# A change to a kernel

A Trainium2 kernel in raw Bass. Each change is traced through the code before it is run; then its result is given, and at the end why.

## The inputs

From the reference program:

~~~python
D_MODEL = 1024
BATCH = 1
SEQ = 256
DEPTH = 2
CHUNK = 64
Q_BLOCK = 128
HEAD_DIM = 64
SB_HEADS = 4
MLA_HEADS = 8
MLA_Q_RANK = 256
MLA_KV_RANK = 128
MLA_NOPE = 64
MLA_ROPE = 32
MLA_V = 64
ROPE_THETA = 10000.0
CK_HEADS = 4
CK_LEFT_CHUNKS = 8
REL_CLIP = 128
D_SB = SB_HEADS * HEAD_DIM
D_MLA = MLA_HEADS * MLA_V
D_CK = CK_HEADS * HEAD_DIM
D_MIX = D_SB + D_MLA + D_CK
IN_SIZES = (D_SB, D_SB, D_SB, MLA_Q_RANK, MLA_KV_RANK, MLA_ROPE, D_CK, D_CK, D_CK)
IN_COLS = sum(IN_SIZES)
IN_SPLITS = tuple(int(v) for v in np.cumsum(IN_SIZES)[:-1])
GROUP_SPLITS = (D_SB, D_SB + D_MLA)
D_FF = 2816
N_EXPERTS = 8
TOP_K = 2
N_DENSE = (DEPTH + 1) // 2
N_MOE = DEPTH // 2
EPS = 1e-6
NEG = -1e30
DEPTH_2 = 1
SSD_EXPAND = 2
D_INNER = SSD_EXPAND * D_MODEL
SSD_HEAD_DIM = 64
SSD_HEADS = D_INNER // SSD_HEAD_DIM
SSD_GROUPS = 8
D_STATE = 128
SSD_CONV = 4
SSD_CHUNK = 128
SSD_CONV_DIM = D_INNER + 2 * SSD_GROUPS * D_STATE
SSD_NORM_GROUP = D_INNER // SSD_GROUPS
ATTN_BLOCK = 128
def setup_inputs(seed=0):
    out = dict(first_inputs(seed))
    for name, value in second_inputs(seed + 1).items():
        if name != "x":
            out[name + "_2"] = value
    return out
def setup_inputs(seed=0):
    import zlib
    import numpy as np
    out = dict(_drawn_inputs(seed))
    spreads = {}
    factors = {'mla_q_norm': 2.801,
     'mla_q_qknorm': 3.122,
     'ck_q_qknorm': 3.772,
     'ck_k_qknorm': 3.929,
     'ssd_conv_b_2': 4.431,
     'q_norm_g_2': 8.0,
     'k_norm_g_2': 8.0,
     'ffn_conv_b_2': 4.606}
    for name, (base, spread) in spreads.items():
        noise = np.random.default_rng([zlib.crc32(name.encode()), seed]).standard_normal(out[name].shape)
        drawn = base * np.exp(spread * noise) if base else spread * noise
        out[name] = __import__('jax').numpy.asarray(drawn.astype(out[name].dtype))
    for name, factor in factors.items():
        out[name] = (out[name] * factor).astype(out[name].dtype)
    return out
~~~

## The kernel

This version passes the check below. Parts that the changes do not touch are left out, as marked.

~~~python
from contextlib import ExitStack, contextmanager
import numpy as np
import concourse.bass as bass
from concourse import mybir
F32 = mybir.dt.float32
FR = mybir.dt.float32r
I32 = mybir.dt.int32
ALU = mybir.AluOpType
ACT = mybir.ActivationFunctionType
AX = mybir.AxisListType
T, D, FF, NE = 256, 1024, 2816, 8
KT = D // 128
FT = FF // 128
# ... lines 14 to 16 left out
NS = 4
# ... lines 18 to 37 left out
        (key, name, idx, [(k, n0, 512) for k in range(FT - 4, FT)]) for n0 in (0, 512)]
# ... lines 39 to 98 left out
    off, at = [], 0
    for _, _, _, blocks in p:
# ... lines 101 to 104 left out
COLS = {}
def _cols():
    at = 0
# ... lines 108 to 142 left out
class Signal:
    def __init__(self, sem, again):
        self.sem, self.n, self.at, self.named, self.again = sem, 0, {}, set(), again
    def up(self, key=None, by=1):
# ... lines 147 to 153 left out
        assert key not in self.named, key
        self.named.add(key)
        self.at[key] = self.n
class Unit:
    def __init__(self, K, e, done, own):
        self.K, self.e, self.done, self.own, self.held, self.q, self.free = K, e, done, own, {}, 0, []
    def wait_ge(self, signal, *keys):
        for key in keys:
            value = key if isinstance(key, int) else signal.at[key] if self.K.counted else 0
            if value > self.held.get(id(signal), 0):
                self.held[id(signal)] = value
                if self.e is not None:
                    self.e.wait_ge(signal.sem, value)
class Tensor(Unit):
    def __init__(self, K, e):
        super().__init__(K, e, K.pe, [K.pe])
        self.free = [[] for _ in range(8)]
    def take(self, b):
        for signal, key in self.free[b]:
            self.wait_ge(signal, key)
    def given(self, b, *when):
        self.free[b] = when
    def mm(self, out, lhsT, rhs, start, stop, done=None):
        inc = done is not None and self.done.up(done if done is not True else None)
        if self.e is not None:
            i = self.e.matmul(out, lhsT, rhs, start=start, stop=stop, skip_group_check=True)
            if inc:
                i.then_inc(self.done.sem, inc)
    def mm3(self, out, l, r, start, stop, done=None):
# ... lines 183 to 187 left out
        for _ in range(n):
            self.mm(self.K.ps[b][:, 0:256], self.K.cst("ones"), self.K.cstt[:, 0:256], True, True)
    def tr(self, out, in_, done=None):
        n = in_.shape[0]
        inc = done is not None and self.done.up(done)
        if self.e is not None:
            i = self.e.transpose(out, in_, self.K.cst("ident")[0:n, 0:n])
            if inc:
                i.then_inc(self.done.sem, inc)
    def chunk(self):
# ... lines 198 to 203 left out
        cols = blocks[0][2] * len(blocks)
        return q, self.K.whi[:, q % NS, 0:cols], self.K.wlo[:, q % NS, 0:cols], blocks
class Vector(Unit):
    def __init__(self, K, e):
        super().__init__(K, e, K.dve, [K.dve, K.lo])
    def last(self):
        self.wait_ge(self.done, self.done.n)
    def ts(self, out, in0, s1, s2, op0, op1=None, key=None, own=True):
        if own:
            self.last()
        inc = self.done.up(key)
        if self.e is not None:
            i = self.e.tensor_scalar(out, in0, s1, None, op0) if op1 is None else self.e.tensor_scalar(out, in0, s1, s2, op0, op1)
            i.then_inc(self.done.sem, inc)
    def tt(self, out, a, b, op, key=None, own=True):
        if own:
            self.last()
        inc = self.done.up(key)
        if self.e is not None:
            self.e.tensor_tensor(out, a, b, op).then_inc(self.done.sem, inc)
    def stt(self, out, a, s, b, op0, op1, key=None, own=True):
        if own:
            self.last()
        inc = self.done.up(key)
        if self.e is not None:
            self.e.scalar_tensor_tensor(out=out, in0=a, scalar=s, in1=b, op0=op0, op1=op1).then_inc(self.done.sem, inc)
    def red(self, out, a, op, key=None, own=True, negate=False):
        if own:
            self.last()
        inc = self.done.up(key)
        if self.e is not None:
            self.e.tensor_reduce(out, a, AX.X, op, negate=negate).then_inc(self.done.sem, inc)
    def copy(self, out, a, key=None, own=True):
        if own:
            self.last()
        inc = self.done.up(key)
        if self.e is not None:
            self.e.tensor_copy(out, a).then_inc(self.done.sem, inc)
    def recip(self, out, a, key=None, own=True):
# ... lines 243 to 245 left out
        if self.e is not None:
            self.e.reciprocal(out, a).then_inc(self.done.sem, inc)
    def scan(self, out, a, key=None, own=True):
# ... lines 249 to 251 left out
        if self.e is not None:
            self.e.tensor_tensor_scan(out, a, a, 0.0, ALU.add, ALU.bypass).then_inc(self.done.sem, inc)
    def split_to(self, n):
        K = self.K
        while self.q < n:
            q = self.q
            self.q += 1
            m, blocks, at = K.chunks[q]
            for a in K.acc_before.get(q, ()):
                accumulate(K, self, a)
            if q in K.keep_before:
                dve_keep(K, self, K.keep_before[q])
            cols = blocks[0][2] * len(blocks)
            self.wait_ge(K.hi, q + 1)
            inc = K.lo.up()
            if self.e is not None:
                src, hi = K.ring[:, m % RING, at:at + cols], K.whi[:, q % NS, 0:cols]
                i = self.e.tensor_tensor(K.wlo[:, q % NS, 0:cols], src, hi.bitcast(F32), ALU.subtract)
                i.then_inc(K.lo.sem, inc)
    def rstd(self, y, ms, n, root, key=None, at=0, inverse=False):
        t = self.K.r_t[:, 0:n]
        self.wait_ge(self.K.act, root)
        first = self.K.sd[:, at:at + n] if inverse else y
# ... lines 275 to 278 left out
        self.stt(y, t, 1.5, first, ALU.add, ALU.mult, key=key)
class Scalar(Unit):
    def __init__(self, K, e):
        super().__init__(K, e, K.act, [K.act, K.hi])
    def last(self):
        self.wait_ge(self.done, self.done.n)
    def act(self, out, a, fn, key=None, own=True, scale=1.0, bias=0.0, accum=None):
        if own:
            self.last()
        inc = self.done.up(key)
        if self.e is not None:
            if fn == ACT.Copy:
                i = self.e.activation(out, a, fn, scale=scale)
            elif accum is None:
                i = self.e.activation(out, a, fn, scale=scale, bias=bias)
            else:
                i = self.e.activation(out, a, fn, scale=scale, bias=bias, accum_out=accum)
            i.then_inc(self.done.sem, inc)
    def split_to(self, n, fence=None):
        K = self.K
        while self.q < n:
            q = self.q
            self.q += 1
            m, blocks, at = K.chunks[q]
            cols = blocks[0][2] * len(blocks)
            self.wait_ge(K.full[m % RING], 16 * (m // RING + 1))
            if q >= NS:
                self.wait_ge(K.pe, ("w", q - NS if fence is None else earlier(q, fence, NS)))
            inc = K.hi.up()
            if self.e is not None:
                i = self.e.activation(K.whi[:, q % NS, 0:cols], K.ring[:, m % RING, at:at + cols], ACT.Copy)
                i.then_inc(K.hi.sem, inc)
def act_logs_ahead(K, a):
    if a.e is not None:
        a.e.preload_act_table_set("natural_log_exp_and_others")
def act_inverse_roots(K, a, n, key, at=0):
    sd = K.sd[:, at:at + n]
    a.act(sd, K.ssq[:, at:at + n], ACT.Ln, bias=K.col("eps"))
# ... lines 317 to 322 stand in the diff
        self.m = 0
    def load_to(self, n, fence=None):
        K = self.K
        while self.m < n:
# ... lines 327 to 332 left out
            if self.e is not None:
                index = K.slots[m]
                cols = sum(n for _, _, n in K.plan[index][3])
                off = K.off[index]
                src = K.wstream[off * 128:(off + cols) * 128].rearrange("(p c) -> p c", p=128)
                self.e.dma_start(K.ring[:, m % RING, 0:cols], src).then_inc(full.sem, inc)
def earlier(m, fence, ring):
    return fence - 1 - (fence - 1 - m) % ring
def when_few(K, x, body, first, then):
# ... lines 342 to 346 left out
        K.over = (head, [s.n for s in x.own], x.q)
# ... lines 348 to 353 left out
    with x.e.If(v <= 128):
        first()
        assert head == [s.n for s in x.own]
        for s, n, m in zip(x.own, head, tail):
            x.e.wait_ge(s.sem, n)
            x.e.sem_inc(s.sem, m - n)
# ... lines 360 to 362 left out
        after, ended = x.q, [s.n for s in x.own]
    with x.e.Else():
        K.again = True
# ... lines 366 to 372 left out
        K.again = False
    x.held = held
def when_over(K, x, body, first=None, then=None):
# ... lines 376 to 389 left out
    else:
# ... lines 391 to 398 left out
        with x.e.Else():
# ... lines 400 to 405 left out
            for s, n, m in zip(x.own, head, tail):
                if m > n:
                    x.e.wait_ge(s.sem, n)
                    x.e.sem_inc(s.sem, m - n)
# ... lines 410 to 415 left out
    out, parts, k = [], [], 0
# ... lines 417 to 429 left out
def accumulate(K, v, m, rows=(0, 1)):
    _, _, idx, blocks = K.plan[K.slots[m]]
# ... lines 432 to 437 left out
        key = ("acc", m) if j == len(blocks) - 1 else None
# ... lines 439 to 454 left out
        for half, b in enumerate((6, 7)):
# ... lines 456 to 464 left out
def dve_keep(K, v, n):
    layer, g = SUMMED[n]
    v.wait_ge(K.pe, ("accsum", n))
    if n in GATES:
        v.wait_ge(K.s_gates, 16 * GATES.index(n) + 16)
        for half in range(2):
            cols = slice(512 * half, 512 * half + 512)
# ... lines 472 to 474 left out
def act_gate_bias(K, a, n):
    at = GATES.index(n)
    if at:
        a.wait_ge(K.dve, ("keep", GATES[at - 1]))
    if a.e is not None:
        a.e.dma_start(K.gate1, K.gates_d[0, D * at:D * at + D].partition_broadcast(128)).then_inc(K.s_gates.sem, 16)
def pe_start(K, pe):
    def idle(n):
        for _ in range(n):
# ... lines 484 to 510 left out
    for n, dst in enumerate((K.sin, K.cos)):
# ... lines 512 to 561 left out
def act_root_ahead(K, a, fn=ACT.Sqrt):
# ... lines 563 to 581 left out
    v.stt(rs, t, 1.5, rs, ALU.add, ALU.mult, key=(s, "rs"))
# ... lines 583 to 588 left out
def pe_norm_t(K, pe, s, halves=((0, 8),), way=None):
    banks = TURNED.get(s, (4, 5, 6, 7))
    for p, (j0, j1) in enumerate(halves):
        if p:
            pe.idle(SPARE[s], 2)
        for i in range(2):
            pe.wait_ge(K.dve, after_rows(s, p if len(halves) > 1 else 1, i, way))
# ... lines 596 to 610 left out
def ready(K, pe, s):
    def block(k):
# ... lines 613 to 615 left out
def pe_turn(K, pe, s, src, nblk, last, by=None, banks=(4, 5, 6, 7), np_=128, first=0):
# ... lines 617 to 625 left out
def turned(K, j, banks=(4, 5, 6, 7), np_=128):
    b = banks[(j // 2) % len(banks)]
    return K.ps[b][0:np_, 256 * (j % 2):256 * (j % 2) + 256]
def act_gained(K, a, s, hi, nblk, gain, banks=(4, 5, 6, 7), first=0):
# ... lines 630 to 632 left out
def dve_gained(K, v, s, hi, lo, nblk, gain, banks=(4, 5, 6, 7), first=0):
# ... lines 634 to 648 left out
    stage, parts = BETWEEN.get(s, (None, {}))
    if j in parts:
        x.split_to(K.parts[stage][0] + parts[j])
def act_mod_t(K, a, s, shift=None):
# ... lines 653 to 664 left out
def dve_mod_t(K, v, s, scale, shift=None, first=0, last=KT):
    def low(j):
        v.wait_ge(K.act, (s, "hi", j))
        src, hi = K.rtmp4[:, j % 4, :], K.hT[:, j, :].bitcast(F32)
# ... lines 669 to 683 left out
def pe_rows(K, pe, key, lhs, kt, banks=(0, 1, 2, 3), by=(("dve", 0), ("dve", 1)), block=None, at_part=None):
    at = 0
    for n0, n, parts in groups(K, key, kt):
# ... lines 687 to 705 left out
def row_groups(K, x, key, kt, banks=(0, 1, 2, 3)):
    at = 0
    for n0, n, parts in groups(K, key, kt):
# ... lines 709 to 735 left out
    parts = K.parts[key]
# ... lines 737 to 777 left out
def pe_broadcast(K, pe, s, banks, halves=(0, 1)):
    for half in halves:
# ... lines 780 to 790 left out
    for half in range(2):
# ... lines 792 to 795 left out
    for signal in (K.pe, K.act, K.dve):
# ... lines 797 to 803 left out
    last = {}
# ... lines 805 to 812 left out
    sb = jobs(4, kind="sb", which=None, c0=0, q=heads64(K.sbq), k=heads64(K.sbk),
              v=lambda h, kb: K.proj[:, kb, SBV + 64 * h:SBV + 64 * h + 64])
# ... lines 815 to 829 left out
    pair = (2 * (x % 2), 2 * (x % 2) + 1)
# ... lines 831 to 859 left out
    for g, dst, src in turned_weights(K, x, job):
# ... lines 861 to 866 left out
    for g, dst, src in turned_weights(K, x, job):
# ... lines 868 to 875 left out
    for g, _, _ in turned_weights(K, x, job):
# ... lines 877 to 883 left out
def dve_values(K, v, s, x, job, weight=None):
    i, h0, n, which = job["i"], job["h0"], job["n"], job["which"]
    src = K.ps[6][:, 0:n * 64].rearrange("p (h d) -> p h d", h=n)
# ... lines 887 to 890 left out
        v.copy(d, src, key=(s, x, "o"), own=False)
# ... lines 892 to 900 left out
        v.tt(d, src, rden.unsqueeze(2).to_broadcast([128, n, 64]), ALU.mult, key=(s, x, "o"))
def dve_softmax(K, v, s, x, job):
    i, h0, n, S, which = job["i"], job["h0"], job["n"], job["S"], job["which"]
# ... lines 904 to 908 left out
        src = K.ps[2 * (x % 2) + j][:, 0:n // 2 * S].rearrange("p (h s) -> p h s", h=n // 2)
# ... lines 910 to 912 left out
    i, h0, n, which = job["i"], job["h0"], job["n"], job["which"]
# ... lines 914 to 923 left out
    z, _, _ = stick(K, job)
# ... lines 925 to 927 left out
        src = K.ps[2 * (x % 2) + j][:, 0:n // 2 * S].rearrange("p (h s) -> p h s", h=n // 2)
# ... lines 929 to 932 left out
        z, t, _ = stick(K, js[x])
        a.act(t, z, ACT.Abs, key=(s, x, "abs"), own=False)
    for x in SB:
        z, t, _ = stick(K, js[x])
# ... lines 937 to 939 left out
        z, t, _ = stick(K, js[x])
        a.wait_ge(K.act, (s, x, "small"))
        a.act(t, t, ACT.Ln, bias=1.0, key=(s, x, "ln"), own=False)
def act_stick(K, a, s, x, job):
    z, _, _ = stick(K, job)
    a.wait_ge(K.dve, (s, x, "log"))
    a.act(z, z, ACT.Exp, key=(s, x, "p"))
# ... lines 947 to 953 left out
    v.tt(z, z, r, ALU.subtract, key=(s, x, "log"))
# ... lines 955 to 959 left out
def act_head_roots(K, a, s, m, n, between=None):
# ... lines 961 to 964 left out
def act_head_norms(K, a, s, vs, n, d, between=None):
# ... lines 966 to 974 left out
def dve_head_scaled(K, v, s, vs, n, d, between=None):
# ... lines 976 to 984 left out
def dve_head_norms(K, v, s, vs, n, d, between=None):
# ... lines 986 to 997 left out
        v.tt(b, x2, sin, ALU.mult, own=False)
        v.tt(c, x2, cos, ALU.mult, own=False)
        v.tt(d, x1, sin, ALU.mult, own=False)
        v.tt(x1, a, b, ALU.subtract)
        v.tt(x2, c, d, ALU.add, own=False, key=s if h0 + m == n else None)
def columns(K, key, kt, banks):
    for n, (n0, w, parts) in enumerate(groups(K, key, kt)):
        at = 2 * n % len(banks)
# ... lines 1006 to 1074 left out
def act_turned(K, a, s, dst, nblk, np_=128, gain=None, banks=(4, 5, 6, 7)):
# ... lines 1076 to 1081 left out
def dve_turned(K, v, s, dst, nblk, gain, np_=128, banks=(4, 5, 6, 7)):
# ... lines 1083 to 1085 left out
def act_mixer(K, a, l):
    s = f"m{l}"
    js = mixer_jobs(K)
    first = K.parts[f"inA{l}"][0]
    def ahead(n):
        a.split_to(first + n)
    def take(key, dst, kt, banks, then=None):
# ... lines 1093 to 1101 left out
    if a.e is not None:
        a.e.dma_start(K.bias, K.bias_d[:, l, :, :]).then_inc(K.s_bias.sem, 16)
# ... lines 1104 to 1189 left out
    first = K.parts[f"inA{l}"][0]
    def ahead(n):
        v.split_to(first + n)
    def take(key, dst, kt, banks, then=None):
# ... lines 1194 to 1204 left out
    done = [0]
# ... lines 1206 to 1289 left out
def pe_gate_up(K, pe, s, key, lhs, tiles, at_part=None, block=None):
    for c, (n0, n, _) in enumerate(groups(K, key + "g", KT)):
        for which in range(2):
            use = ((0, 1), (2, 3))[c % 2][which:which + 1] if tiles == 1 else (2 * which, 2 * which + 1)
            for b in use:
                pe.take(b)
            k = 0
            while k < KT:
                if at_part is not None:
                    at_part(pe.q - K.parts[key + "g"][0])
                q, hi, lo, blocks = pe.chunk()
                for j in range(len(blocks)):
                    o = slice(j * n, j * n + n)
                    if block is not None and c == which == 0:
                        block(k)
                    for i, b in enumerate(use):
                        pe.mm3(K.ps[b][:, 0:n], lhs(k, i), (hi[:, o], lo[:, o]), k == 0, k == KT - 1,
                               done=("w", q) if i == tiles - 1 and j == len(blocks) - 1 else None)
                    k += 1
            for i, b in enumerate(use):
                pe.given(b, (K.dve, (s, "h", c, i)) if which else (K.act, (s, "sil", c, i)))
            if which == 0 and c:
                pe_turn_hidden(K, pe, s, c - 1, n=512, tiles=tiles)
    K.pe.here((s, "up"))
def next_bank(K, name):
    K.bank[name] = 4 + K.turns % 2
# ... lines 1316 to 1327 left out
    src = K.ps[K.bank.get((s, "ht", c, i), 4)][:, 0:n].rearrange("p (q t) -> p q t", t=128)
    return src, *(h[:, 4 * c:4 * c + n // 128, 128 * i:128 * i + 128] for h in hf)
def act_turn_hidden(K, a, s, hf, c, n, tiles, before):
    for i in range(tiles):
        src, hi, _ = hidden(K, s, hf, c, n, i)
# ... lines 1333 to 1335 left out
        a.act(hi, src, ACT.Copy, key=(s, "hhi", c, i), own=False)
def dve_turn_hidden(K, v, s, hf, c, n, tiles):
    for i in range(tiles):
        src, hi, lo = hidden(K, s, hf, c, n, i)
        v.wait_ge(K.act, (s, "hhi", c, i))
        v.tt(lo, src, hi.bitcast(F32), ALU.subtract, key=(s, "hlo", c, i), own=False)
def act_gate_up(K, a, s, key, tiles, hf, before=None, at_part=None, at=0):
    for c, (n0, n, parts) in enumerate(groups(K, key + "g", KT)):
# ... lines 1344 to 1354 left out
        last = groups(K, key + "u", KT)[c][2][-1]
        a.split_to(min(last + 1 + NS, K.fence(last)))
def dve_gate_up(K, v, s, key, tiles, hf, at_part=None, at=0):
    wide = FF // 512 - 1
    for c, (n0, n, parts) in enumerate(groups(K, key + "g", KT)):
# ... lines 1360 to 1362 left out
        if c:
            dve_turn_hidden(K, v, s, hf, c - 1, 512, tiles)
        last = groups(K, key + "u", KT)[c][2][-1]
        v.split_to(min(last + NS + (c < wide if tiles == 1 else n == 512), K.fence(last)))
        for i in range(tiles):
            b = 2 * (c % 2) + 1 if tiles == 1 else 2 + i
            v.wait_ge(K.act, (s, "sil", c, i))
            v.wait_ge(K.pe, ("w", last))
# ... lines 1371 to 1377 stand in the diff
        if at_part is not None:
            at_part(d)
        pe.wait_ge(K.dve, turned_by(max(k for k, _, _ in K.chunks[q][1])))
        q, hi, lo, blocks = pe.chunk()
        last = d == len(K.parts[key]) - 1
        order = [(j, i) for j in range(len(blocks)) for i in range(tiles)]
        if last:
            order.sort(key=lambda ji: ji[1])
        for j, i in order:
            k, n0, _ = blocks[j]
            o = slice(j * 512, j * 512 + 512)
            end = i == tiles - 1 and j == len(blocks) - 1
            done = ("w", q) if end else (s, "first tile") if last and j == len(blocks) - 1 else None
            pe.mm3(K.ps[banks[2 * i + n0 // 512]][:, :], lhs(k, i), (hi[:, o], lo[:, o]), k == 0, k == FT - 1, done=done)
# ... lines 1392 to 1398 stand in the diff
    pe_gate_up(K, pe, "ff", "ffn", hrows(K), 2, block=ready(K, pe, "nf0"))
    pe_down(K, pe, "ff", "ffnd", lambda k, i: pair(K.hf, k, i), 2, (0, 1, 2, 3), lambda k: ("ff", "hlo", k // 4, 1),
            at_part=lambda d: pe_turn_hidden(K, pe, "ff", 5, 256, 2) if d == 4 else None)
def act_dense(K, a):
    act_gate_bias(K, a, 3)
    act_gate_up(K, a, "ff", "ffn", 2, K.hf, at_part=lambda: act_gate_bias(K, a, 6), at=3)
    parts = K.parts["ffnd"]
# ... lines 1406 to 1410 left out
    parts = K.parts["ffnd"]
# ... lines 1412 to 1415 left out
def dve_down(K, v, s, parts, gate, norm, bank=0):
    v.split_to(min(parts[-1] + NS - 1, K.fence(parts[-1])))
    for half in range(2):
# ... lines 1419 to 1436 left out
def pe_routing(K, pe):
    def back(j):
        for part, src in enumerate((K.hT, K.hTl)):
# ... lines 1440 to 1448 left out
    block = ready(K, pe, "nf1")
# ... lines 1450 to 1476 left out
    for half in range(2):
# ... lines 1478 to 1489 left out
    a.act(ex, ex, ACT.Exp, key="ex")
    act_broadcast(K, a, "g3", (6, 7))
def dve_routing(K, v):
    lg, one, two, t, r = (K.route(n) for n in ("lg", "one", "two", "t", "r"))
    gat, rank = (K.route(n) for n in ("gat", "rank"))
    m1, m2, ix = (K.rt[:, 128 + 2 * q:130 + 2 * q] for q in range(3))
    w1, w2, ex = (K.rt[:, 134 + 2 * q:136 + 2 * q] for q in range(3))
    v.wait_ge(K.pe, "logits")
    v.copy(lg, K.ps[0][:, 256:272].rearrange("p (i e) -> p i e", i=2), key="logits")
    eidx = K.cst("eidx").unsqueeze(1).to_broadcast([128, 2, 8])
# ... lines 1500 to 1511 left out
    v.tt(ex, m2, m1, ALU.subtract, key="ex")
# ... lines 1513 to 1526 left out
    v.tt(gat, gat, t, ALU.add, key="gates")
def dve_place(K, v, g, e, n, par, tile, free):
    rank = K.route("rank")
    if free is not None:
        v.wait_ge(K.pe, free)
    iota = K.cst("iota").unsqueeze(1).to_broadcast([128, n, 128])
    v.last()
    for i in range(2):
        dst = K.P[:, par, i, 0:128 * n].rearrange("p (u t) -> p u t", u=n)
        v.stt(dst, iota, float(128 * tile + 1), rank[:, i, e:e + n].unsqueeze(2).to_broadcast([128, n, 128]), ALU.add, ALU.is_equal,
              key=(g, "place") if i else None, own=False)
# ... lines 1538 to 1550 left out
    src = K.ps[K.bank.get((g, "pick", 2 * p + part), 4)][:, 0:256 * n].rearrange("p (j u t) -> p j u t", j=2, u=n)
    return src, K.xg[part][:, 0:n, 2 * p:2 * p + 2, :].rearrange("p u j t -> p j u t")
def act_pick(K, a, g, n, p0, p1):
    for p in range(p0, p1):
        src, dst = picked(K, g, n, 0, p)
        a.wait_ge(K.pe, (g, "pick", 2 * p))
        a.act(dst, src, ACT.Copy, key=(g, "hi", p), own=False)
def dve_pick(K, v, g, n, p0, p1):
    for p in range(p0, p1):
        src, dst = picked(K, g, n, 1, p)
        v.wait_ge(K.pe, (g, "pick", 2 * p + 1))
        v.copy(dst, src, key=(g, "lo", p), own=False)
def pe_turn_place(K, pe, s, par, u):
    b = next_bank(K, (s, "place"))
    pe.take(b)
    for i in range(2):
        pe.tr(K.ps[b][:, 128 * i:128 * i + 128], K.P[:, par, i, 128 * u:128 * u + 128].bitcast(F32), done=(s, "turned") if i else None)
    pe.given(b, (K.act, (s, "PT")))
def act_place(K, a, s, before):
    a.wait_ge(K.pe, (s, "turned"))
# ... lines 1571 to 1625 stand in the diff
    s, u, g, last = moe_marks(e, over)
    key = f"moe{e}" + "x" * over
# ... lines 1628 to 1654 stand in the diff
    act_turn_hidden(K, a, s, K.hf1, 5, 256, 1, None)
    if picks_next(e, over):
        for d in (7, 9):
# ... lines 1658 to 1664 stand in the diff
    key = f"moe{e}" + "x" * over
# ... lines 1666 to 1688 stand in the diff
    v.split_to(min(parts[-1] + 1 + NS, K.fence(parts[-1])))
def pe_moe(K, pe):
    pe_routing(K, pe)
    pe.wait_ge(K.act, ("rows", 1, 1, 1))
    pe_pick(K, pe, ("g", 0), 2, 0, 0, 8)
# ... lines 1694 to 1700 stand in the diff
        s, u, g, last = moe_marks(e, True)
# ... lines 1702 to 1708 stand in the diff
def act_moe(K, a):
    act_routing(K, a)
    for e in range(NE):
        act_expert(K, a, e)
    a.wait_ge(K.dve, "most")
    def over(e):
# ... lines 1715 to 1717 left out
    def squares(way):
        by = ("x", 7) if way else ("e", 7)
# ... lines 1720 to 1725 left out
    when_over(K, a, lambda: [over(e) for e in range(NE)], then=squares)
def dve_moe(K, v):
    dve_routing(K, v)
    for e in range(NE):
        dve_expert(K, v, e)
    v.last()
    def end():
# ... lines 1733 to 1750 stand in the diff
        v.split_to(K.parts["xbc"][0] + 2)
        dve_mod_t(K, v, "n1", K.col("n1", 0, 8))
    when_few(K, v, lambda: [over(e) for e in range(NE)], end, norm)
def pe_cols(K, pe, key, n_blocks, last, block, banks=(0, 1, 2, 3), at_block=None):
    def product(part, j, k):
        q, hi, lo, _ = part
# ... lines 1757 to 1810 left out
def pe_halves(K, pe, key, u0, u1, banks):
    for u in range(u0, u1):
        pair = banks[u // 2]
# ... lines 1814 to 1841 left out
ROWS_AT = {8: ("X", 0, 0), 10: ("X", 1, 0), 12: ("X", 0, 4), 14: ("X", 1, 4), 16: ("X", 0, 8), 18: ("X", 1, 8), 20: ("X", 0, 12), 22: ("X", 1, 12),
# ... lines 1843 to 1845 left out
def pe_ssd(K, pe):
    a_, X, Brow, ET, st, xbc = K.dts[:, 1], K.X, K.Brow, K.ET, K.st, K.xbc
    def at_block(j):
        if j in ROWS_AT:
            kind, i, q0 = ROWS_AT[j]
# ... lines 1851 to 1931 left out
def act_ssd(K, a):
# ... lines 1933 to 1936 left out
    for j in range(33):
# ... lines 1938 to 1942 left out
        if j in ROWS_AT:
            kind, i, q0 = ROWS_AT[j]
# ... lines 1945 to 2046 left out
def pe_gated(K, pe):
# ... lines 2048 to 2052 left out
    def block(k):
# ... lines 2054 to 2184 left out
def dve_windows(K, v):
# ... lines 2186 to 2190 left out
    for x in range(STEPS):
        key, u0, u1, _ = beside(x)
# ... lines 2193 to 2267 left out
def act_second_ffn(K, a):
    def high(j):
        a.wait_ge(K.dve, ("f2", "prod", j))
# ... lines 2271 to 2383 left out
def sync_program(K, sp):
    def load(signal, *pairs):
        for dst, src in pairs:
            if sp.e is not None:
                sp.e.dma_start(dst, src).then_inc(signal.sem, 16)
# ... lines 2389 to 2408 left out
    if sp.e is not None:
        sp.e.dma_start(out[:, :, 0:512], K.x[:, :, 0:512]).then_inc(K.s_out.sem, 16)
    for i in range(2):
        sp.wait_ge(K.dve, ("f2", "y", i, 1))
        if sp.e is not None:
            sp.e.dma_start(out[:, i, 512:1024], K.x[:, i, 512:1024]).then_inc(K.s_out.sem, 16)
    sp.wait_ge(K.s_out, 48)
class Kernel:
# ... lines 2417 to 2422 stand in the diff
        self.hi, self.lo = signal("high_split"), signal("low_split")
        self.full = [signal(f"ring_full{r}") for r in range(RING)]
# ... lines 2425 to 2430 stand in the diff
        self.off, _ = offsets(whole_plan())
        self.off = self.off[EARLY_SLOTS:]
        self.order_weights()
        self.memory()
    def order_weights(self):
        first = [n for n, p in enumerate(self.plan) if p[0] == "xbc"][0]
        of = lambda e: [n for n, p in enumerate(self.plan) if p[0] in (f"moe{e}g", f"moe{e}u", f"moe{e}d")]
# ... lines 2438 to 2446 left out
        for m, index in enumerate(self.slots):
            key, _, _, blocks = self.plan[index]
# ... lines 2449 to 2475 left out
    def sb(self, name, shape, dt=F32):
        return self.ctx.enter_context(self.nc.sbuf_tensor(name, shape, dt))
    def cst(self, name):
        a, n = CST[name]
        return self.cstt[:, a:a + n]
    def col(self, name, j=0, n=1):
        a, _ = COLS[name]
# ... lines 2483 to 2486 left out
    def route(self, name):
        q = ("lg", "one", "two", "t", "r", "sel", "gat", "rank").index(name)
        return self.rt[:, 16 * q:16 * q + 16].rearrange("p (i e) -> p i e", i=2)
    def memory(self):
# ... lines 2491 to 2502 left out
        with ExitStack() as c:
            stick = c.enter_context(nc.sbuf_tensor("stick", [128, 2048], F32))
# ... lines 2505 to 2543 left out
        with ExitStack() as c:
            K.hf = [c.enter_context(nc.sbuf_tensor(n, [128, FT, T], FR)) for n in ("hf", "hfl")]
            M = c.enter_context(nc.sbuf_tensor("ffn_w", [128, 5376], F32))
        with ExitStack() as c:
            K.xg = [c.enter_context(nc.sbuf_tensor(n, [128, 2, KT, 128], FR)) for n in ("xg", "xgl")]
            K.hf1 = [c.enter_context(nc.sbuf_tensor(n, [128, FT, 128], FR)) for n in ("hf1", "hf1l")]
# ... lines 2550 to 2556 stand in the diff
        with ExitStack() as c:
            K.att_w = c.enter_context(nc.sbuf_tensor("att_w", [128, 4096], F32))
        K.hT = sb("hT", [128, KT, T], FR)
        K.hTl = sb("hTl", [128, KT, T], FR)
        two = lambda w: w.rearrange("p (i n) -> p i n", i=2)
        K.proj = two(W[:, 0:3904])
# ... lines 2563 to 2566 left out
        K.mq, K.kf = two(W[:, 12096:13632]), two(W[:, 13632:15168])
        K.sums = two(W[:, 12096:14144])
        K.stick = [(K.rtmp, K.gate[:, 0:512], K.gate[:, 512:1024]), (W[:, 15168:16192], stick[:, 0:1024], stick[:, 1024:2048])]
        K.bias = W[:, 16192:17216].rearrange("p (h s) -> p h s", h=4)
# ... lines 2571 to 2577 stand in the diff
        K.X = two(B[:, 0:4096])
        K.Brow = B[:, 4096:5120]
        K.ET = [w.rearrange("p (h i t) -> p h i t", h=4, i=2) for w in (B[:, 5120:6144], aux[:, 512:1536])]
        K.four = B[:, 5120:5376].rearrange("p (i n) -> p i n", i=2)
# ... lines 2582 to 2594 left out
def build(nc, args):
    with ExitStack() as ctx:
        K = Kernel(nc, ctx, args)
        K.begin(False)
        sync_program(K, Sync(K, None))
# ... lines 2600 to 2605 stand in the diff
        def _(e):
            sync_program(K, Sync(K, e))
        @block.tensor
        def _(e):
            tensor_program(K, Tensor(K, e))
        @block.vector
        def _(e):
            vector_program(K, Vector(K, e))
# ... lines 2614 to 2619 stand in the diff
    out = np.empty(total * 128, np.float32)
    for (key, name, idx, blocks), o in zip(p, off):
        w = inputs[name][idx]
# ... lines 2623 to 2687 left out
~~~

## The check

Each version is built for the chip and then run in the instruction-level simulator with its race detector on. The run must end, and the outputs must be finite and agree with the reference within bounds. A version can fail by a data race, a semaphore race, a deadlock, NaN or inf, wrong values, a read of memory that it has not written, or a refusal by the build. The simulator fills memory that was never written with NaN and refuses most reads of bytes that still belong to an earlier tile.

## Change 1, to the kernel above

~~~diff
--- before.py
+++ after.py
@@ -317,6 +317,9 @@
     a.act(sd, sd, ACT.Exp, scale=-0.5, key=key)
 def act_roots(K, a, n, key, at=0):
     a.act(K.sd[:, at:at + n], K.ssq[:, at:at + n], ACT.Sqrt, bias=K.col("eps"), key=key)
+class Pool(Unit):
+    def __init__(self, K, e):
+        super().__init__(K, e, None, [])
 class Sync(Unit):
     def __init__(self, K, e):
         super().__init__(K, e, K.sp, K.full)
@@ -1371,7 +1374,7 @@
             if c >= 2:
                 v.wait_ge(K.pe, (s, "ht", c - 2, i))
             v.tt(K.hrow[tiles][:, c % 2, i, 0:n], K.ps[b][:, 0:n], K.sil[tiles][:, c % 2, i, 0:n], ALU.mult, key=(s, "h", c, i), own=False)
-def pe_down(K, pe, s, key, lhs, tiles, banks, turned_by, at_part=None):
+def pe_down(K, pe, s, key, lhs, tiles, banks, turned_by, at_part=None, by="dve"):
     for b in banks:
         pe.take(b)
     for d, q in enumerate(K.parts[key]):
@@ -1392,7 +1395,7 @@
     K.pe.here((s, "down"))
     for i in range(tiles):
         for half in range(2):
-            pe.given(banks[2 * i + half], (K.dve, (s, "y", i, half)))
+            pe.given(banks[2 * i + half], (K.act if by == "act" else K.dve, (s, "y", i, half)))
 def pair(hf, k, i=0):
     return tuple(h[:, k, 128 * i:128 * i + 128] for h in hf)
 def pe_dense(K, pe):
@@ -1571,55 +1574,81 @@
     if before is not None:
         a.wait_ge(K.pe, (before, "prod", 3))
     a.act(K.PT[:, :], K.ps[K.bank.get((s, "place"), 4)][:, 0:256], ACT.Copy, key=(s, "PT"), own=False)
-def pe_product(K, pe, s, n, split):
+def pe_product(K, pe, s, n):
     i, half = n // 2, n % 2
     b = next_bank(K, (s, "prod", n))
     pe.take(b)
     pe.wait_ge(K.act, (s, "PT"))
     pe.wait_ge(K.dve, (s, "y", 0, half))
     PT, cols = K.PT[:, 128 * i:128 * i + 128], slice(512 * half, 512 * half + 512)
-    if split:
-        pe.mm(K.ps[b][:, :], PT, K.ys[:, 0, cols], True, False)
-        pe.mm(K.ps[b][:, :], PT, K.ys[:, 1, cols], False, True, done=(s, "prod", n))
-    else:
-        pe.mm(K.ps[b][:, :], PT.bitcast(F32), K.y[:, cols], True, True, done=(s, "prod", n))
+    pe.mm(K.ps[b][:, :], PT.bitcast(F32), K.y[:, cols], True, True, done=(s, "prod", n))
     pe.given(b, (K.dve, (s, "add", n)))
-def dve_add(K, v, s, e, n, split):
+def dve_add(K, v, s, e, n):
     i, half = n // 2, n % 2
     cols = slice(512 * half, 512 * half + 512)
     src, gate = K.ps[K.bank.get((s, "prod", n), 4)][:, :], K.route("gat")[:, i, e:e + 1]
     v.wait_ge(K.pe, (s, "prod", n))
-    if split and e == 0:
-        v.wait_ge(K.dve, "gates")
-        v.ts(K.experts[:, i, cols], src, gate, None, ALU.mult, key=(s, "add", n), own=False)
-    else:
-        dst = (K.experts if split else K.x)[:, i, cols]
-        v.stt(dst, src, gate, dst, ALU.mult, ALU.add, key=(s, "add", n), own=n == 0)
+    dst = K.x[:, i, cols]
+    v.stt(dst, src, gate, dst, ALU.mult, ALU.add, key=(s, "add", n), own=n == 0)
 def dve_fold(K, v, n, step):
     i, half = n // 2, n % 2
     cols = slice(512 * half, 512 * half + 512)
-    v.wait_ge(K.act, ("g3", "gate", half))
+    one, two = (K.chosen[:, c, i, cols] for c in range(2))
     if step == 0:
-        v.tt(K.experts[:, i, cols], K.experts[:, i, cols], K.gate[:, cols], ALU.mult)
+        v.wait_ge(K.s_gathered[i], 32)
+        v.ts(one, one, K.share[:, 0, i:i + 1], None, ALU.mult)
+    elif step == 1:
+        v.stt(one, two, K.share[:, 1, i:i + 1], one, ALU.mult, ALU.add)
+    elif step == 2:
+        v.wait_ge(K.act, ("g3", "gate", half))
+        v.tt(one, one, K.gate[:, cols], ALU.mult)
     else:
-        v.tt(K.x[:, i, cols], K.x[:, i, cols], K.experts[:, i, cols], ALU.add)
-def act_finish(K, a, s, parts):
+        v.tt(K.x[:, i, cols], K.x[:, i, cols], one, ALU.add)
+def dve_slots(K, v):
+    one, two, t, r, rank = (K.route(n) for n in ("one", "two", "t", "r", "rank"))
+    w1, w2 = (K.rt[:, 134 + 2 * q:136 + 2 * q] for q in range(2))
+    at = K.rt[:, 128:130]
+    eidx = K.cst("eidx").unsqueeze(1).to_broadcast([128, 2, 8])
+    v.ts(r, rank, 128.5, None, ALU.is_lt)
+    v.ts(t, eidx, 1.5, None, ALU.is_gt)
+    v.tt(r, r, t, ALU.mult)
+    for c, (choice, w) in enumerate(((one, w1), (two, w2))):
+        v.tt(t, choice, r, ALU.mult)
+        v.red(at, t, ALU.add)
+        v.tt(K.share[:, c, :], at, w, ALU.mult)
+        v.stt(t, eidx, -128.0, rank, ALU.mult, ALU.add)
+        v.tt(t, t, choice, ALU.mult)
+        v.red(at, t, ALU.add)
+        v.ts(at, at, 1023.0, 895.0, ALU.add, ALU.min)
+        v.copy(K.slot_at[:, c, :], at, key="slots" if c else None)
+def gpsimd_program(K, g):
+    g.wait_ge(K.dve, "slots")
+    g.wait_ge(K.s_stored, 16 * (NE - 1))
+    for i in range(2):
+        for c in range(2):
+            if g.e is not None:
+                g.e.indirect_dma_start(K.chosen[:, c, i, :], None, K.slots_d[:, :],
+                                       bass.IndirectOffsetOnAxis(ap=K.slot_at[:, c, i:i + 1], axis=0)).then_inc(K.s_gathered[i].sem, 16)
+def act_store(K, a, s, e, parts):
+    if e >= 2:
+        a.wait_ge(K.s_stored, 16 * (e - 1))
     for half in range(2):
         a.wait_ge(K.pe, ("w", parts[-1 if half else -3]))
-        a.act(K.ys[:, 0, 512 * half:512 * half + 512], K.ps[6 + half][:, :], ACT.Copy, key=(s, "yhi", half), own=False)
-def dve_finish(K, v, s, parts, split, halves=(0, 1)):
+        a.act(K.ys[:, e % 2, 512 * half:512 * half + 512], K.ps[6 + half][:, :], ACT.Copy, key=(s, "y", 0, half), own=False)
+    a.last()
+    if a.e is not None:
+        a.e.dma_start(K.slots_d[128 * e:128 * e + 128, :], K.ys[:, e % 2, :]).then_inc(K.s_stored.sem, 16)
+def dve_finish(K, v, s, parts, halves=(0, 1)):
     for half in halves:
         cols = slice(512 * half, 512 * half + 512)
         v.wait_ge(K.pe, ("w", parts[-1 if half else -3]))
-        if split:
-            v.wait_ge(K.act, (s, "yhi", half))
-            v.tt(K.ys[:, 1, cols], K.ps[6 + half][:, :], K.ys[:, 0, cols].bitcast(F32), ALU.subtract, key=(s, "y", 0, half), own=False)
-        else:
-            v.tt(K.y[:, cols], K.ps[6 + half][:, :], K.gate[:, cols], ALU.mult, key=(s, "y", 0, half), own=False)
+        v.tt(K.y[:, cols], K.ps[6 + half][:, :], K.gate[:, cols], ALU.mult, key=(s, "y", 0, half), own=False)
 def moe_marks(e, over=False):
     if over:
         return ("x", e), 0, ("x", e), ("x", e - 1) if e else ("e", 7)
     return ("e", e), e % 2, ("g", e // 2), ("e", e - 1) if e else None
+def scattered(e, over):
+    return over or e == NE - 1
 def picks_next(e, over):
     return e % 2 and e < NE - 1 and not over
 def pe_expert(K, pe, e, over=False):
@@ -1628,27 +1657,25 @@
     def block(k):
         pe.wait_ge(K.act, (g, "hi", k // 2))
         pe.wait_ge(K.dve, (g, "lo", k // 2))
-    def at_up(n):
-        if e and not over and 3 <= n < 7:
-            pe_product(K, pe, last, n - 3, True)
     def at_down(d):
         if d == 2:
             pe_turn_hidden(K, pe, s, 5, 256, 1)
         if d in (6, 8) and picks_next(e, over):
             pe_pick(K, pe, ("g", e // 2 + 1), 2, (e // 2 + 1) % 2, 2 * d - 12, 2 * d - 8)
-        if d == 9:
+        if d == 9 and scattered(e, over):
             pe_turn_place(K, pe, s, 0 if over else e // 2 % 2, u)
         if e == NE - 1 and not over and d == FT - 1:
-            pe_product(K, pe, s, 0, False)
-            pe_product(K, pe, s, 2, False)
-    pe_gate_up(K, pe, s, key, lambda k, i: (K.xg[0][:, u, k, :], K.xg[1][:, u, k, :]), 1, at_part=at_up, block=block)
-    pe_down(K, pe, s, key + "d", lambda k, i: pair(K.hf1, k), 1, (6, 7), lambda k: (s, "hlo", k // 4, 0), at_part=at_down)
+            pe_product(K, pe, s, 0)
+            pe_product(K, pe, s, 2)
+    pe_gate_up(K, pe, s, key, lambda k, i: (K.xg[0][:, u, k, :], K.xg[1][:, u, k, :]), 1, block=block)
+    pe_down(K, pe, s, key + "d", lambda k, i: pair(K.hf1, k), 1, (6, 7), lambda k: (s, "hlo", k // 4, 0), at_part=at_down,
+            by="dve" if scattered(e, over) else "act")
 def act_expert(K, a, e, over=False):
     s, u, g, last = moe_marks(e, over)
     key = f"moe{e}" + "x" * over
     def finish():
         if e and not over:
-            act_finish(K, a, last, K.parts[f"moe{e - 1}d"])
+            act_store(K, a, last, e - 1, K.parts[f"moe{e - 1}d"])
     act_gate_up(K, a, s, key, 1, K.hf1, before=last and (last, "down"), at_part=finish)
     parts = K.parts[key + "d"]
     a.split_to(parts[2] + NS - 1)
@@ -1658,7 +1685,8 @@
             a.split_to(parts[d] + NS - 1)
             act_pick(K, a, ("g", e // 2 + 1), 2, d - 7, d - 5)
     a.split_to(parts[10] + NS - 1)
-    act_place(K, a, s, last)
+    if scattered(e, over):
+        act_place(K, a, s, last if over else None)
     a.split_to(min(parts[-1] + 1 + NS, K.fence(parts[-1])))
 def dve_expert(K, v, e, over=False):
     s, u, g, last = moe_marks(e, over)
@@ -1666,23 +1694,20 @@
     def at_up():
         first = K.parts[key + "g"][0]
         v.split_to(first + NS - 1)
-        if e and not over:
-            dve_finish(K, v, last, K.parts[f"moe{e - 1}d"], True)
-            for n in range(4):
-                v.split_to(first + 4 + n + NS - 1)
-                dve_add(K, v, last, e - 1, n, True)
+        if e == 1 and not over:
+            dve_slots(K, v)
     dve_gate_up(K, v, s, key, 1, K.hf1, at_part=at_up)
     parts = K.parts[key + "d"]
     v.split_to(parts[2] + NS - 1)
     dve_turn_hidden(K, v, s, K.hf1, 5, 256, 1)
     if e == NE - 1 and not over:
-        for n in range(8):
-            v.split_to(parts[3 + 2 * n] + NS - 1)
-            dve_fold(K, v, n // 2, n % 2)
+        for n in range(16):
+            v.split_to(parts[3 + n] + NS - 1)
+            dve_fold(K, v, n // 4, n % 4)
         return
     if picks_next(e, over):
         v.split_to(parts[4] + NS - 1)
-        dve_place(K, v, ("g", e // 2 + 1), e + 1, 2, (e // 2 + 1) % 2, 0, (("e", e - 2), "turned") if e > 2 else None)
+        dve_place(K, v, ("g", e // 2 + 1), e + 1, 2, (e // 2 + 1) % 2, 0, (("g", e // 2 - 1), "pick", 7) if e > 2 else None)
         for d in (8, 10):
             v.split_to(parts[d] + NS - 1)
             dve_pick(K, v, ("g", e // 2 + 1), 2, d - 8, d - 6)
@@ -1694,7 +1719,7 @@
     for e in range(NE):
         pe_expert(K, pe, e)
     for n in (1, 3):
-        pe_product(K, pe, ("e", 7), n, False)
+        pe_product(K, pe, ("e", 7), n)
     K.pe.here(("e", 7, "products"))
     pe.wait_ge(K.dve, "most")
     def over(e):
@@ -1702,7 +1727,7 @@
         pe_pick(K, pe, g, 1, 0, 0, 8)
         pe_expert(K, pe, e, True)
         for n in range(4):
-            pe_product(K, pe, s, n, False)
+            pe_product(K, pe, s, n)
     def turn(way):
         pe_norm_t(K, pe, "n1", ((0, 4), (4, 8)), way)
     when_over(K, pe, lambda: [over(e) for e in range(NE)], then=turn)
@@ -1733,18 +1758,18 @@
         s, parts = ("e", 7), K.parts["moe7d"]
         for half in range(2):
             v.split_to(min(parts[-1] + (NS if half else 0), K.fence(parts[-1])))
-            dve_finish(K, v, s, parts, False, (half,))
+            dve_finish(K, v, s, parts, (half,))
             v.split_to(K.fence(parts[-1]))
             for i in range(2):
-                dve_add(K, v, s, 7, 2 * i + half, False)
+                dve_add(K, v, s, 7, 2 * i + half)
     def over(e):
         s, u, g, last = moe_marks(e, True)
         dve_place(K, v, g, e, 1, 0, 1, (last, "turned"))
         dve_pick(K, v, g, 1, 0, 4)
         dve_expert(K, v, e, True)
-        dve_finish(K, v, s, K.parts[f"moe{e}xd"], False)
+        dve_finish(K, v, s, K.parts[f"moe{e}xd"])
         for n in range(4):
-            dve_add(K, v, s, e, n, False)
+            dve_add(K, v, s, e, n)
     def norm(way):
         dve_eps(K, v, "n1")
         dve_root(K, v, "n1")
@@ -2417,6 +2442,7 @@
     def __init__(self, nc, ctx, args):
         self.nc, self.ctx = nc, ctx
         (self.wstream, self.cols_d, self.rows_d, self.cst_d, self.bias_d, self.pos_d, self.x_d, self.gates_d, self.out_d) = args
+        self.slots_d = nc.dram_tensor("expert_slots", (NE * 128, D), F32, kind="Internal").ap()
         signal = lambda n: Signal(ctx.enter_context(nc.semaphore(n)), lambda: self.again)
         self.again = False
         self.pe, self.act, self.dve, self.sp = signal("pe_done"), signal("act_done"), signal("dve_done"), None
@@ -2425,6 +2451,7 @@
         self.s_cols, self.s_first, self.s_rest, self.s_x = signal("columns"), signal("first_constants"), signal("other_inputs"), signal("rows_in")
         self.s_early = [signal(f"modulation{n}") for n in range(EARLY_SLOTS)]
         self.s_bias, self.s_out, self.s_gates = signal("bias"), signal("stored"), signal("gate_biases")
+        self.s_stored, self.s_gathered = signal("slots_stored"), [signal(f"rows_gathered{i}") for i in range(2)]
         self.signals = [self.pe, self.act, self.dve, self.hi, self.lo, *self.full]
         self.counted, self.bank = False, {}
         self.plan = plan()
@@ -2550,7 +2577,7 @@
             K.P = c.enter_context(nc.sbuf_tensor("place", [128, 2, 2, 256], FR))
             K.PT = c.enter_context(nc.sbuf_tensor("place_t", [128, 256], FR))
             K.steps = c.enter_context(nc.sbuf_tensor("steps", [128, 256], FR))
-            K.ys = c.enter_context(nc.sbuf_tensor("ys", [128, 2, D], FR))
+            K.ys = c.enter_context(nc.sbuf_tensor("ys", [128, 2, D], F32))
         with ExitStack() as c:
             K.yT = [c.enter_context(nc.sbuf_tensor(n, [128, 16, T], FR)) for n in ("yT", "yTl")]
         A, B = sb("wa", [128, 8192]), sb("wb", [128, 9024])
@@ -2571,7 +2598,8 @@
         K.sil = {t: M[:, at:at + 1024 * t].rearrange("p (b i n) -> p b i n", b=2, i=t) for t, at in ((2, 0), (1, 3328))}
         K.hrow = {t: M[:, at + 1024 * t:at + 2048 * t].rearrange("p (b i n) -> p b i n", b=2, i=t) for t, at in ((2, 0), (1, 3328))}
         K.y = M[:, 0:1024]
-        K.experts = two(K.att_w[:, 0:2048])
+        K.chosen = K.att_w[:, 0:4096].rearrange("p (c i n) -> p c i n", c=2, i=2)
+        K.share, K.slot_at = sb("share", [128, 2, 2]), sb("slot_at", [128, 2, 2], I32)
         K.gat2, K.val = (M[:, at:at + 512].rearrange("p (b t) -> p b t", b=2) for at in (0, 512))
         K.xbc = A[:, 0:8192].rearrange("p (b t) -> p b t", b=32)
         K.XS, K.XD = A[:, 0:2048], A[:, 2048:4096]
@@ -2600,6 +2628,7 @@
         tensor_program(K, Tensor(K, None))
         vector_program(K, Vector(K, None))
         scalar_program(K, Scalar(K, None))
+        gpsimd_program(K, Pool(K, None))
         K.begin(True)
         block = ctx.enter_context(nc.Block())
         @block.sync
@@ -2614,6 +2643,9 @@
         @block.scalar
         def _(e):
             scalar_program(K, Scalar(K, e))
+        @block.gpsimd
+        def _(e):
+            gpsimd_program(K, Pool(K, e))
 def pack_stream(inputs):
     p = whole_plan()
     off, total = offsets(p)
~~~

### Trace

1. Hunks in order.
- `class Pool`: a Unit for the gpsimd queue, with no signals of its own.
- `pe_down(..., by)`: banks 6 and 7 may now be given back by ACT under `(s, "y", 0, half)`.
- `pe_product`, `dve_add`: the split form is gone. They read `K.y` and `K.PT` and update `K.x`.
- `dve_fold`: four steps over `K.chosen`, `K.share`, `K.gate`, `K.x`; it waits on `s_gathered[i]`.
- `dve_slots`: computes `K.share` and `K.slot_at` from `K.rt`.
- `gpsimd_program`: four indirect gathers from `slots_d` into `K.chosen`.
- `act_store`: PSUM banks 6, 7 to `K.ys[:, e % 2]`, then a DMA to `slots_d`, semaphore `s_stored`.
- `dve_finish`, `scattered`, `pe_expert`, `act_expert`, `dve_expert`: expert 7 and the overflow keep the product; experts 0 to 6 store.
- The place-buffer wait becomes `(("g", e // 2 - 1), "pick", 7)`.
- `pe_moe`, `dve_moe`: arguments only.
- `Kernel`, memory, build: `slots_d`, three semaphores, `ys` as F32, `chosen` as 4096 columns of `att_w`, `share`, `slot_at`, the gpsimd block.

2. Slot arithmetic. `dve_place` compares `iota + 128*tile + 1` with `rank`, so ranks begin at 1. The constants `1023.0` and `is_gt 1.5` fit `eidx = 8 - e`; its definition is left out. Then the index is -128(8-e) + rank + 1023 = 128e + rank - 1. Expert 0, rank 1 gives 0; expert 3, rank 128 gives 511; expert 6, rank 128 gives 895. Expert 7 gives at least 896 and is clamped to 895, with share 0 because `r` is multiplied by `eidx > 1.5`. Rank 129 of expert 2 gives 384, a written row, with share 0 from `is_lt 128.5`. All indices stay in rows 0 to 895, written by the seven stores. Whether `one`, `two`, `w1` and `w2` still hold their values after routing rests on lines left out.

3. Shapes. `t` is [128,2,8]; `red` over X gives [128,2], matching `at`, `w` and `share[:, c, :]`. The int32 `slot_at` is written by `copy` with key `"slots"` on the last, and gpsimd waits for it. The gather destination is [128,1024] and the DRAM rows are 1024 wide. The Trainium skill gives indirect DMA to GPSIMD, so the engine is right.

4. PSUM handoff. For expert 0, PE gives banks 6 and 7 to `(K.act, (("e",0),"y",0,half))`. `act_store` in `act_expert(1)` sets exactly those keys. PE's next `take` in expert 1's `pe_down` waits for them, and the act program reaches the store in its `at_part` of gate/up, before any wait on expert 1's down product. For expert 7 `by` is "dve", and `dve_finish` sets the keys. No cycle or missing key is seen here.

5. Does `K.y` collide with `ys`? The blocks are released and reused. `xg` 16384 + `hf1` 22528 + `P` 4096 + `PT` 1024 + `steps` 1024 = 45056 bytes, so `ys` covers 45056 to 53248. `hf` and `hfl` take 45056 too, so `ffn_w` also begins there and `K.y = M[:, 0:1024]` is the same memory as `ys[:, 0]`. Store 6 reads `ys[:, 0]`. `dve_finish` for expert 7 writes it in `end()`, after `dve_expert(7)` ran fold step 0 with `v.wait_ge(K.s_gathered[i], 32)`. Those gathers follow `g.wait_ge(K.s_stored, 16 * (NE - 1))`, 112, the full total of seven stores. That closes it. `sil` and `hrow` for one tile start at column 3328, past `ys`.

6. `K.chosen` takes all 16384 bytes of `att_w`, which by the same stacking is `hT` plus `hTl`. Formerly only the first half was used. The gathers start after all seven stores, hence after PE's expert 6 products and the routing's reads. Folds precede the next norm in DVE order. What `pe_pick` reads is left out; the `("rows", 1, 1, 1)` wait suggests row copies, not `hTl`.

7. Place buffers. At e=3, `dve_place` rewrites parity 0, read by group 0's picks; the new wait is `(("g",0),"pick",7)`. At e=5 it is group 1, parity 1. In the main pass only expert 7 turns its place matrix, and nobody overwrites group 3, which is parity 1; the overflow writes parity 0 and waits for `(last, "turned")`. `act_place(7, None)` is the first writer of `PT`, so no reader precedes it. The overflow's first one waits for `(("e",7),"prod",3)`.

8. Fold loop: n=0 uses parts[3], n=7 parts[10], n=15 parts[18]. PE has a `d == FT - 1` case, so there are 22 parts, and parts[18]+3 is parts[21]. Steps 0 to 3 of each quarter are ordered by `last()`. For n//4 = 0,1 the tile is 0; for 2,3 it is 1. `s_gathered[i]` gets exactly two increments of 16 and is waited at 32, which is complete.

9. Reuse of `ys`. Can the wait in `act_store` be met without the store it means? The lines are `if e >= 2: a.wait_ge(K.s_stored, 16 * (e - 1))` and `dma_start(...).then_inc(K.s_stored.sem, 16)`.
- e=0: no wait, store 0 issued from `ys[:,0]`.
- e=1: no wait, store 1 issued from `ys[:,1]`. Nothing makes ACT wait for store 0 first.
- e=2: wait for 16, then ACT overwrites `ys[:,0]`. Stores 0 and 1 have both been issued, and both raise `s_stored`. Store 1's increments, or a mixture, can make 16 while store 0 is still reading.
- e=4: wait for 48, with stores 0 to 3 issued, total 64. Wait 32 at e=3 does not fix store 2 against store 3.
- e=6: wait for 80 with 96 issued.

10. Does a queue order close this? Both stores come from ACT. The Trainium skill's DMA page says completion is not FIFO per issuing engine and that two DMAs in flight sharing one semaphore let the later one's early engine completions fill the count; it asks for one semaphore per in-flight slot. `a.last()` covers only ACT instructions. The PE waits between stores say nothing about a store's completion. The ring's `K.full[m % RING]` and `s_gathered[i]` are kept apart, unlike this one. No line closes the question, so the wait is ambiguous, and the write to `ys[:, 0]` at e=2 is unordered with store 0's read.

11. Weighing. The values, layout, keys and the final gather hold on the printed lines. The remaining fault is the shared `s_stored` with waits at partial totals, first met at `act_store` for e=2. In time an expert is much longer than one 512 KiB store, so the values would probably be right, but a detector that looks at ordering should report a wait that different increments can satisfy. The forecast is a semaphore race, with some doubt whether the detector takes stores of one queue as ordered.

Verdict before the run: it fails with a semaphore race (chance of passing: 35 in 100).

### Result

The version failed with a semaphore race.

~~~text
SemaphoreRace: Activation (I-25524) waits for semaphore $124 slots_stored >= 16, which can be met by Activation (I-25138) (incremented it to 16) and also by Activation (I-25336) (incremented it to 32): on hardware the wait may pass after either.
~~~

## Trying a fix

Steps 9 and 10 found this fault. The message's `slots_stored >= 16` is `act_store`'s wait at e=2; I-25138 and I-25336 are stores 0 and 1. Each half of `K.ys` needs its own semaphore, which keeps the double buffering. `gpsimd_program` must then wait for both totals.

~~~diff
--- before.py
+++ after.py
@@ -1624,5 +1624,6 @@
 def gpsimd_program(K, g):
     g.wait_ge(K.dve, "slots")
-    g.wait_ge(K.s_stored, 16 * (NE - 1))
+    for i in range(2):
+        g.wait_ge(K.s_stored[i], 16 * ((NE - i) // 2))
     for i in range(2):
         for c in range(2):
@@ -1632,5 +1633,5 @@
 def act_store(K, a, s, e, parts):
     if e >= 2:
-        a.wait_ge(K.s_stored, 16 * (e - 1))
+        a.wait_ge(K.s_stored[e % 2], 16 * (e // 2))
     for half in range(2):
         a.wait_ge(K.pe, ("w", parts[-1 if half else -3]))
@@ -1638,5 +1639,5 @@
     a.last()
     if a.e is not None:
-        a.e.dma_start(K.slots_d[128 * e:128 * e + 128, :], K.ys[:, e % 2, :]).then_inc(K.s_stored.sem, 16)
+        a.e.dma_start(K.slots_d[128 * e:128 * e + 128, :], K.ys[:, e % 2, :]).then_inc(K.s_stored[e % 2].sem, 16)
 def dve_finish(K, v, s, parts, halves=(0, 1)):
     for half in halves:
@@ -2452,5 +2453,6 @@
         self.s_early = [signal(f"modulation{n}") for n in range(EARLY_SLOTS)]
         self.s_bias, self.s_out, self.s_gates = signal("bias"), signal("stored"), signal("gate_biases")
-        self.s_stored, self.s_gathered = signal("slots_stored"), [signal(f"rows_gathered{i}") for i in range(2)]
+        self.s_stored = [signal(f"slots_stored{i}") for i in range(2)]
+        self.s_gathered = [signal(f"rows_gathered{i}") for i in range(2)]
         self.signals = [self.pe, self.act, self.dve, self.hi, self.lo, *self.full]
         self.counted, self.bank = False, {}
~~~

Before each wait, only stores of the same half have raised its semaphore, and their total is exactly the awaited count: 16 at e=2 and 3, 32 at e=4 and 5, 48 at e=6. Gpsimd waits for 64 and 48, four and three stores. One more semaphore is needed. The gathers, the rows of expert 7 that are never written, and the left-out routing lines have not yet been shown clean, so some doubt remains. Chance of passing: 80 in 100.

The patched version passed the check.

The pass confirms that one semaphore per half of `K.ys` closes the reported race; the patched version was not run on a chip. It cures the fault and keeps both buffers, so a store may still overlap the next expert's. "Each half of `K.ys` needs its own semaphore" is too strong: one semaphore with a wait for `16 * e` would also order the reuse, though then only stores 0 and 1 could still overlap. No run tested the gpsimd waits alone.

## Why change 1 failed

The deciding rule is in the Trainium skill's DMA page: completion is not FIFO per issuing engine, and two DMAs in flight on one semaphore can fill each other's count. Before the change no DMA read `ys`; its two parts passed between ACT, DVE and PE under compute semaphores. By that page a chip is exposed too: expert 0's output in `ys[:, 0]` could be overwritten while being stored. The work of about two experts lies between the store and the overwrite, which makes that unlikely in time, but nothing orders it.

The trace in hindsight. The forecast of a semaphore race was right, and steps 9 and 10 decided it. Step 9 goes too far for a chip where it says that store 1's increments alone can make 16 while store 0 is still reading. The two stores have the same shape and come from one queue, so they use the same 16 rings, and within a ring store 1's increment comes after store 0's read. Only a mixture, with both increments from some engines and none from another, leaves store 0 still reading.

Step 5 says "`sil` and `hrow` for one tile start at column 3328"; `hrow` starts at 3328 + 1024 = 4352, still past `ys`. Step 10 says `s_gathered[i]` is among those "kept apart, unlike this one"; two gathers share each one, as step 8 says, and the wait for the full 32 protects it.

Steps 2 and 6 rested partly on left-out lines (`eidx`, the routing values, what `pe_pick` reads). The patched version changes neither the slot arithmetic nor the placement of `K.chosen`, so its pass suggests, but does not prove beyond the inputs checked, that those doubts were unfounded. The doubt in step 11 is settled for these stores: the detector does not take the `slots_stored` increments of these two stores of one queue as ordered when it judges the wait for 16.

To carry over. When a change rotates buffers through DMAs that share one semaphore, list which DMAs are already issued at each wait. A wait below their full total does not show that the intended one has finished, unless the increments it does not count are ordered after those it counts.
